# A change to a kernel

A Trainium2 kernel in raw Bass for eight cores. Each change is traced through the code before it is run; then its result is given, and at the end why.

## The inputs

From the reference program:

~~~python
D_MODEL = 1024
BATCH = 1
SEQ = 2048
DEPTH = 1
CONV_WIDTH = D_MODEL
CONV_K = 3
MLA_HEADS = 8
QK_NOPE = 128
QK_ROPE = 64
V_HEAD = 128
Q_LORA = 384
KV_LORA = 256
MLA_WIDTH = MLA_HEADS * V_HEAD
ROPE_THETA = 10000.0
Q_BLOCK = 128
EPS = 1e-6
_SEGMENTS = [CONV_WIDTH, CONV_WIDTH, CONV_WIDTH, CONV_WIDTH,
             Q_LORA, KV_LORA, QK_ROPE, MLA_WIDTH,
             D_MODEL, D_MODEL]
N_IN = int(sum(_SEGMENTS))
SPLIT_POINTS = [int(v) for v in np.cumsum(_SEGMENTS)[:-1]]
kernel_name = "hybrid_conv_mla_gated_merge"
_drawn_inputs = setup_inputs
def setup_inputs(seed: int = 0) -> dict:
    key = jax.random.key(seed)
    ks = jax.random.split(key, 20)
    f32 = jnp.float32
    def w(k, shape, fan_in):
        return jax.random.normal(k, shape, f32) * (fan_in ** -0.5)
    def gain(k, shape):
        return 1.0 + 0.01 * jax.random.normal(k, shape, f32)
    x = jax.random.normal(ks[0], (BATCH, SEQ, D_MODEL), f32)
    c = jax.random.normal(ks[1], (BATCH, D_MODEL), f32)
    positions = jnp.broadcast_to(jnp.arange(SEQ, dtype=jnp.int32)[None, :], (BATCH, SEQ))
    return {
        "x": x,
        "c": c,
        "positions": positions,
        "w_ada": w(ks[2], (DEPTH, D_MODEL, 3 * D_MODEL), D_MODEL) * 0.1,
        "b_ada": 0.01 * jax.random.normal(ks[3], (DEPTH, 3 * D_MODEL), f32),
        "g_pre": gain(ks[4], (DEPTH, D_MODEL)),
        "w_in": w(ks[5], (DEPTH, D_MODEL, N_IN), D_MODEL),
        "conv_w": w(ks[6], (DEPTH, CONV_K, CONV_WIDTH), CONV_K),
        "w_conv_out": w(ks[7], (DEPTH, CONV_WIDTH, D_MODEL), CONV_WIDTH),
        "g_q": gain(ks[8], (DEPTH, Q_LORA)),
        "w_uq": w(ks[9], (DEPTH, Q_LORA, MLA_HEADS * (QK_NOPE + QK_ROPE)), Q_LORA),
        "g_kv": gain(ks[10], (DEPTH, KV_LORA)),
        "w_ukv": w(ks[11], (DEPTH, KV_LORA, MLA_HEADS * (QK_NOPE + V_HEAD)), KV_LORA),
        "w_mla_out": w(ks[12], (DEPTH, MLA_WIDTH, D_MODEL), MLA_WIDTH),
        "w_out": w(ks[13], (DEPTH, D_MODEL, D_MODEL), D_MODEL),
        "g_post": gain(ks[14], (DEPTH, D_MODEL)),
    }
def setup_inputs(seed=0):
    import zlib
    import numpy as np
    out = dict(_drawn_inputs(seed))
    spreads = {}
    factors = {'b_ada': 5.474,
     'g_pre': 8.0,
     'g_q': 22.993,
     'w_uq': 6.15,
     'g_kv': 24.445,
     'w_ukv': 3.416,
     'w_mla_out': 3.444,
     'g_post': 64.0}
    for name, (base, spread) in spreads.items():
        noise = np.random.default_rng([zlib.crc32(name.encode()), seed]).standard_normal(out[name].shape)
        drawn = base * np.exp(spread * noise) if base else spread * noise
        out[name] = __import__('jax').numpy.asarray(drawn.astype(out[name].dtype))
    for name, factor in factors.items():
        out[name] = (out[name] * factor).astype(out[name].dtype)
    return out
~~~

## The kernel

This version passes the check below. Parts that the changes do not touch are left out, as marked.

~~~python
from contextlib import ExitStack
import numpy as np
import concourse.bass as bass
from concourse import mybir
CORES = 8
P = 128
SEQ, D = 2048, 1024
KD = D // P
SB = SEQ // P
RUN = P // CORES
OWN = SB * RUN
TB = OWN // P
CONV_K = 3
# ... lines 14 to 17 left out
HEADS, NOPE, ROPE, VD = 8, 128, 64, 128
HALF = ROPE // 2
Q_LORA, KV_LORA = 384, 256
KQ, KL = Q_LORA // P, KV_LORA // P
# ... lines 22 to 26 left out
CH = 512
# ... lines 28 to 34 left out
C_BADA = 0
C_GPRE = C_BADA + 3 * KD
C_GQ = C_GPRE + KD
C_CONV = C_GQ + KQ
C_GPOST = C_CONV + CONV_K * KD
C_ROW = C_GPOST + KD
N_CST = C_ROW + 1
# ... lines 42 to 64 left out
GKV_IN, HMASK_IN, INVF_IN = (D, KV_LORA), (D + KV_LORA, HALO), (D + KV_LORA + HALO, HALF)
# ... lines 66 to 70 left out
    at = START_LOADS.index
# ... lines 72 to 80 left out
def _unit(kind, i, tile=None):
    if tile is not None and tile not in W_TILES:
        W_TILES.append(tile)
        TILES.append(tile)
    UNITS.append((kind, i, W_TILES.index(tile) if tile is not None else None))
def _behind(*work):
    EXTRA.setdefault(len(UNITS) - 1, []).append(work)
def _plan():
    for b in range(SB):
        _unit("kv", b, ("xt", b))
    w1 = 0
    for j in range(KQ):
        _unit("qlat", j, ("w1", w1))
        w1 += 1
    stat = 0
    for i in range(KD):
        for kind in "vcbz":
            _unit(kind, i, ("w1", w1))
            w1 += 1
            if (kind, i) == ("c", 1):
                _unit("qss", 0)
# ... lines 102 to 104 left out
                TILES.append(("stat", stat))
                stat += 1
        if 1 <= i <= KL + 1:
            _unit("kvb", i - 1)
    for j in range(KD):
        _unit("ga", j, ("w1", w1 + j))
# ... lines 111 to 122 stand in the diff
        _behind("level", 2 * j, 2 * j + 2)
        if j in (5, 6):
            _unit("gg", j - 5)
        if j in (4, 6):
            _unit("kt", (j // 2 - 2, KL))
# ... lines 128 to 147 stand in the diff
            _behind("high", j // 3)
        if j in (4, 7):
            _behind("low", j // 3 - 1)
        if j in (1, 2, 4, 5, 7):
            first = {1: 4, 2: 6, 4: 8, 5: 10, 7: 12}[j]
            _behind("scale", first, first + 2)
        if j in (2, 3, 5, 6):
            _unit("kt", ((j - 2) // 3, (j - 2) % 3))
    for j in range(KD):
        _unit("zz", j, ("w1", w1 + j))
        if j == 0:
            _behind("scale", 14, 16)
        if j == 2:
            _behind("high", 3)
            _behind("low", 2)
        if j == 5:
# ... lines 164 to 174 stand in the diff
W_FINAL = len(W_TILES)
for _t in [("uv", i) for i in range(2)] + [("mo", i) for i in range(KD)] + [("wo", i) for i in range(KD)]:
    W_TILES.append(_t)
    TILES.append(_t)
UNIT_AT = {(kind, i): n for n, (kind, i, _) in enumerate(UNITS)}
TILE_AT = {t: s for s, t in enumerate(TILES)}
# ... lines 181 to 187 left out
DEEP_TO = TILE_AT[("w1", KQ + 5 * KD + 2)]
# ... lines 189 to 197 left out
for _kind, _i, _ in UNITS:
    if _kind == "qr":
        ROTARY[_i] = len(ROTARY)
def tile_width(t):
    kind = t[0]
    if kind in ("uq", "qr"):
        return 2 * Q_LORA
    return 1024
def latent_columns(i):
    n = ROPE if i == KL else P
# ... lines 208 to 272 left out
def build(nc, xo, xtok, pos, cst, crow, gkv, invf, hmask, wada, xall, xt, w1, kvw, uq, qr, uk, uv, mo, wo, out):
    with ExitStack() as ctx:
# ... lines 275 to 278 left out
        def at(name, kib, shape, dt=F32):
            return nc.alloc_sbuf_tensor_at(name, [P] + list(shape), dt, offset=base + int(kib * 1024))
        ones = at("ones", 0, [P])
        ident = at("ident", 0.5, [P])
        ident_b = at("ident_b", 1, [P], BF16)
        mask_b = at("mask_b", 1.25, [P], BF16)
        consts = at("consts", 1.5, [N_CST])
        ada = at("ada", 1.8125, [3 * KD])
        a_col = at("a_col", 1.90625, [KD])
        g_col = at("g_col", 1.9375, [KD])
# ... lines 289 to 299 left out
        k_gain = at("k_gain", 2.59375, [KL])
# ... lines 301 to 323 left out
        qn_hi = at("qn_hi", R, [KQ, OWN], F32R)
        qn_lo = at("qn_lo", R + 3, [KQ, OWN], F32R)
# ... lines 326 to 331 left out
        qd_hi = at("qd_hi", R, [HEADS, OWN], F32R)
        qd_lo = at("qd_lo", R + 8, [HEADS, OWN], F32R)
# ... lines 334 to 348 left out
        qt_hi = at("qt_hi", R, [KL, SB, HEADS, RUN], F32R)
        qt_lo = at("qt_lo", R + 16, [KL, SB, HEADS, RUN], F32R)
# ... lines 351 to 383 left out
        diag = at("diag", R + 28, [KD, P])
# ... lines 385 to 432 left out
        gate_done = sem("gate_done")
# ... lines 434 to 442 left out
        diag_ready = sem("diag_ready")
# ... lines 444 to 453 left out
        u_act = sem("u_act")
# ... lines 455 to 498 left out
        def bank(n):
            return psum[:, n % 8, :]
        def wait_free(eng, n):
            eng.wait_ge(p_free[n % 8], n // 8 + 1)
        def free(ins, n):
            ins.then_inc(p_free[n % 8], 1)
        def unit(*key):
            return UNIT_AT[key]
# ... lines 507 to 512 left out
        def w_buffer_free(eng, j):
# ... lines 514 to 520 left out
            elif f < 2:
                eng.wait_ge(f_full, (f + 1) * HEADS // 2)
            elif f < 2 + KD:
                eng.wait_ge(f_full, HEADS + f - 1)
# ... lines 525 to 544 left out
        def key_columns(k):
            half = 2 * D
# ... lines 547 to 551 left out
        def _(sp):
# ... lines 553 to 559 left out
            def load(s):
# ... lines 561 to 565 left out
                if RAW_BEFORE[s] is not None:
                    before = TILES[RAW_BEFORE[s]]
                    if before[0] == "gate":
                        sp.wait_ge(gate_done, before[1] + 1)
# ... lines 570 to 575 left out
            def load_rows():
                for row, (first, n) in ((gkv, GKV_IN), (hmask, HMASK_IN), (invf, INVF_IN)):
                    sp.dma_start(rows_in[0:1, first:first + n], row).then_inc(row_in, 16)
            def load_start(t):
# ... lines 580 to 582 left out
                elif kind == "kw":
                    for part in range(KL + 1):
                        _, part_i, width = latent_columns(part)
                        first = part_i.start + i * KD // 2 * width
# ... lines 587 to 594 left out
            for n, t in enumerate(START_LOADS):
                load_start(t)
                if n == 0:
                    sp.dma_start(consts[:], cst).then_inc(cst_in, 16)
                if n == 1:
                    load_rows()
            for s, t in enumerate(TILES):
# ... lines 602 to 607 left out
                if t == M_A_BEHIND:
                    for j in range(KD):
                        wait_free(sp, unit("ya", j))
                    sp.dma_start(m_a_d.ap(), m_a[:]).then_inc(ma_out, 16)
                if t == GATE_B_BEHIND:
                    for j in range(KD):
                        wait_free(sp, unit("gb", j))
# ... lines 615 to 625 left out
            for tb in range(TB):
# ... lines 627 to 629 left out
            sp.wait_ge(out_done, 16 * 2 * TB)
        def subtract(eng, out_, x, hi):
            return eng.tensor_tensor(out_, x, hi.bitcast(F32), ALU.subtract)
        def latents(heads, late):
            blocks = slice(OL_EARLY, SB) if late else slice(0, OL_EARLY)
            cols = slice(blocks.start * RUN, blocks.stop * RUN)
            return (o_lat[:, :, heads, blocks].rearrange("p a h b r -> p a h (b r)"),
                    ol_hi[:, :, heads, cols], ol_lo[:, :, heads, cols])
        def latents_low(eng, heads, part, signal):
            x, hi, lo = latents(heads, part == HEADS // 2)
            eng.wait_ge(ol_hi_r, part + 1)
            subtract(eng, lo, x, hi).then_inc(signal, 1)
        def two_heads(pair):
            return slice(2 * pair, 2 * pair + 2)
        @blk.gpsimd
        def _(pool):
            pool.memset(ones[:], 1.0).then_inc(ready, 1)
            pool.memset(ident[:], 0.0).then_inc(ready, 1)
            pool.memset(ident_b[:], 0.0).then_inc(ready, 1)
            pool.wait_ge(ready, 3)
            for m in (ident, ident_b):
                pool.affine_select(out=m[:], in_=m[:], compare_op=ALU.not_equal, fill=1.0, base=0,
                                   pattern=[[-1, P]], channel_multiplier=1).then_inc(ready, 1)
            pool.iota(iota_f[:], pattern=[[1, P]], base=0, channel_multiplier=0,
                      allow_small_or_imprecise_dtypes=True).then_inc(ready, 1)
            def angles(step):
# ... lines 656 to 667 left out
                elif step > 1:
                    turn = (2048.0, 1.0)[(step - 2) // TURN_STEPS]
                    s = (step - 2) % TURN_STEPS
                    if s == 0:
                        ins = pool.tensor_scalar(turns[:], ang[:], float(1.0 / (2.0 * np.pi * turn)), ROUND,
                                                 ALU.mult, ALU.add)
                    elif s == 1:
                        ins = pool.tensor_scalar(turns[:], turns[:], -ROUND, 1.0, ALU.add, ALU.mult)
                    elif s % 2 == 0:
                        ins = pool.tensor_scalar(part[:], turns[:], -TWO_PI[s // 2 - 1] * turn, 1.0, ALU.mult, ALU.mult)
                    else:
                        ins = pool.tensor_tensor(ang[:], ang[:], part[:], ALU.add)
                ins.then_inc(tab_step, 1)
            def key_level():
                pool.wait_ge(st_step, 5)
                wait_free(pool, unit("kvb", KL))
# ... lines 684 to 689 left out
            def key_turn(g):
# ... lines 691 to 693 left out
                if g == 0:
                    pool.wait_ge(tab_sin, 4)
                    pool.wait_ge(qn_lo_r, KQ)
# ... lines 697 to 703 left out
                if g >= 2:
                    pool.wait_ge(p_full, unit("kt", (g - 2, KL)) + 1)
# ... lines 706 to 710 left out
            def h_low(k):
                pool.wait_ge(hhi_ready, k + 1)
                subtract(pool, h_lo[:, k, :], h_f[:, k, :], h_hi[:, k, :]).then_inc(hlo_ready, 1)
            for k in range(KD):
                h_low(k)
            for step in range(TAB_STEPS):
                pool.wait_ge(p_full, unit("v", 0) + step + 1)
# ... lines 718 to 722 left out
        def _(act):
            act.wait_ge(ready, 1)
            act.activation(o_t[:, 0, 3:4], ones[:, 0:1], ACT.Sqrt)
            for f in range(2):
                act.wait_ge(c_full, f + 1)
                act.activation(c_row[:, f * CH:(f + 1) * CH], psum[:, 5 + f, :], ACT.Copy).then_inc(c_ready, 1)
            def prepare(t):
# ... lines 730 to 733 left out
                elif t in W_AT:
# ... lines 735 to 737 left out
                    act.activation(w_split(j)[0][:, 0:tile_width(t)], x, ACT.Copy).then_inc(whi, 1)
# ... lines 739 to 748 left out
            def own_rows(half):
                act.wait_ge(xr_ready, 1 + half)
                act.wait_ge(col_step, KD + 2)
                for k in range(half * KD // 2, (half + 1) * KD // 2):
                    act.activation(h_f[:, k, :], h_f[:, k, :], ACT.Identity, bias=ada[:, k:k + 1],
                                   scale=a_col[:, k:k + 1]).then_inc(hf_ready, 1)
                    act.wait_ge(hf_ready, k + 1)
                    act.activation(h_hi[:, k, :], h_f[:, k, :], ACT.Copy).then_inc(hhi_ready, 1)
            for kind, i in START_LOADS:
                if kind == "xt" and i < FIRST:
                    act.wait_ge(x_in[i], 16)
                    act.activation(x_hi[i][:], x_raw[i][:], ACT.Copy).then_inc(x_hi_r, 1)
# ... lines 761 to 763 left out
            for row, (first, n) in ((half_mask, HMASK_IN), (inv_f, INVF_IN)):
                act.activation(row[:], psum[:, 7, first - D:first - D + n], ACT.Copy).then_inc(c_ready, 1)
            act.activation(k_gain[:], psum[:, 7, 0:KL], ACT.Copy).then_inc(c_ready, 1)
# ... lines 767 to 770 left out
            def y_high(i):
                act.wait_ge(y_ready, i + 1)
                act.activation(y_hi[:, i, :], y_t[:, i % 2, :], ACT.Copy).then_inc(yhi_r, 1)
            def key_extra(what, first=0, end=0):
# ... lines 775 to 783 left out
                elif what == "scale":
                    act.wait_ge(lt_step, 5)
                    for b in range(first, end):
                        act.activation(lat[:, b, :], lat[:, b, :], ACT.Copy, scale=kv_t[:, 2, b:b + 1]).then_inc(lat_n, 1)
                elif what == "high":
                    blocks = slice(4 * first, 4 * first + 4)
                    act.wait_ge(lat_n, 4 * first + 4)
                    act.activation(kn_hi[:, blocks, :], lat[:, blocks, :], ACT.Copy).then_inc(kn_hi_r, 1)
            place = START - 1
            for n, (kind, i, _) in enumerate(UNITS):
# ... lines 794 to 802 left out
                elif kind == "v":
# ... lines 804 to 807 left out
                    if i >= 2:
                        wait_free(act, unit("c", i - 2))
                    act.activation(v_t[:, i % 2, 0:OWN], bank(n)[:, 0:OWN], ACT.Copy).then_inc(u_act, 1)
                    if i == 3:
                        for k in range(KQ):
                            act.wait_ge(qn_f, k + 1)
                            act.activation(qn_hi[:, k, :], q_lat[:, k, :], ACT.Copy).then_inc(qn_hi_r, 1)
                elif kind == "c" and i == KD - 1:
                    act.wait_ge(tab_step, TAB_STEPS)
                    act.activation(s_half[:], ang[:], ACT.Sin, scale=0.5).then_inc(tab_sin, 1)
# ... lines 818 to 820 left out
                elif kind in ("z", "zz"):
                    act.wait_ge(p_full, n + 1)
                    if kind == "zz" and i < 2:
                        wait_free(act, unit("z", KD - 2 + i))
                        act.wait_ge(rotated, 2 * TB)
                    elif i >= 2:
                        wait_free(act, unit(kind, i - 2))
                    if kind == "z" and i >= 2:
                        act.wait_ge(y_ready, i - 1)
                    act.activation(sg_t[:, i % 2, :], bank(n)[:, 0:OWN], ACT.Sigmoid).then_inc(u_act, 1)
                elif kind in ("ga", "gb"):
# ... lines 832 to 840 left out
                    free(act.activation(dst[:, i, :], bank(n)[:, 0:OWN], ACT.Sigmoid), n)
                elif kind == "gg":
                    act.wait_ge(p_full, n + 1)
                    free(act.activation(gg[:, i * CH:(i + 1) * CH], bank(n), ACT.Copy), n)
                elif kind == "kvb":
                    cols, _, width = latent_columns(i)
                    act.wait_ge(p_full, n + 1)
                    free(act.activation(kv_bias[:, cols], bank(n)[:, 0:width], ACT.Copy), n)
                elif kind == "kv":
                    if i == 6:
                        for half in range(2):
                            rows = slice(half * KD // 2, (half + 1) * KD // 2)
                            act.wait_ge(xo_in[half], 16)
# ... lines 854 to 860 left out
                elif kind == "kt":
                    g, a = i
                    cols = slice(g * CH, (g + 1) * CH)
                    dst = kT_hi[:, a, cols] if a < KL else kr_hi[:, cols]
                    act.wait_ge(p_full, n + 1)
                    act.activation(dst, bank(n), ACT.Copy).then_inc(u_act, 1)
                elif kind == "q":
# ... lines 868 to 874 stand in the diff
                    dst = qr_s[:, 8 * tb:8 * tb + 8, 4 * half:4 * half + 4, :].rearrange("p b h r -> p h b r")
                    src = bank(n).rearrange("p (h b r) -> p h b r", h=4, b=8)
                    for h in range(4):
# ... lines 878 to 888 stand in the diff
            def exponentials(u, first, end):
                for b, c, s_bank, off, w in CHUNKS[u][first:end]:
                    if c == 0:
                        act.wait_ge(nm_ready, b + 1)
                    if off == 0 and u >= 2:
                        act.wait_ge(t_full, P_LAST[u - 2] + 1)
                    act.activation(probs[:, u % 2, off:off + w], psum[:, s_bank, 0:w], ACT.Exp,
                                   bias=neg_max[:, b:b + 1], scale=SCALE,
                                   accum_out=row_sum[:, b, c:c + 1]).then_inc(s_free[s_bank], 1)
            exponentials(0, 0, len(CHUNKS[0]))
            for what, u, i in STEPS:
                if what == "turn":
# ... lines 901 to 905 left out
                    act.activation(pt_hi[:, g % 3, 0:w], psum[:, 4 + k % 2, 0:w], ACT.Copy).then_inc(pt_hi_r, 1)
                    if len(A_UNITS[u]) == 1:
                        exponentials(u, i + EXP_AHEAD, i + EXP_AHEAD + 1)
                    if u == len(A_UNITS) - 1:
# ... lines 910 to 912 left out
                        for pair in OL_PAIRS[i]:
                            x, hi, _ = latents(two_heads(pair), False)
                            act.activation(hi, x, ACT.Copy).then_inc(ol_hi_r, 1)
                        if i == HEADS // 2 - 1:
                            for f in range(F_EARLY):
                                prepare(W_TILES[W_FINAL + f])
                elif what == "out":
                    k = TURNS[what, u, i]
                    act.wait_ge(t_full, k + 1)
                    for a in range(KL):
                        ins = act.activation(o_lat[:, a, :, i, :],
                                             psum[:, 4 + k % 2, a * P:(a + 1) * P].rearrange("p (h r) -> p h r", r=RUN),
# ... lines 925 to 931 left out
            act.activation(hi, x, ACT.Copy).then_inc(ol_hi_r, 1)
            for f in range(F_EARLY, 4):
                prepare(W_TILES[W_FINAL + f])
            for h in range(HEADS):
                act.wait_ge(f_free[h % 4], h // 4 + 1)
                act.activation(o_hi[:, h, :], o_g[:, h, :], ACT.Copy).then_inc(og_hi_r, 1)
            prepare(W_TILES[W_FINAL + 4])
            for n in range(KD):
                prepare(W_TILES[W_FINAL + RING_F + n])
                act.wait_ge(m_ready, n + 1)
                act.activation(m_hi[:, n, :], m_a2[:, n, :], ACT.Copy).then_inc(m_hi_r, 1)
# ... lines 943 to 955 left out
        def _(dve):
            def newton(r, root, mean, step, done):
# ... lines 958 to 963 left out
                dve.scalar_tensor_tensor(out=r, in0=root, scalar=1.5, in1=r, op0=ALU.add, op1=ALU.mult).then_inc(step, 1)
# ... lines 965 to 967 left out
            dve.tensor_scalar(mask_b[:], iota_f[:], consts[:, C_ROW:C_ROW + 1], MASKED, ALU.is_gt, ALU.mult).then_inc(ready, 1)
            def modulation(t, column):
                x = tile_in(dve, t)
                dve.scalar_tensor_tensor(out=x, in0=x, scalar=1.0, in1=c_row[:], op0=ALU.mult, op1=ALU.mult,
                                         accum_out=ada[:, column:column + 1])\
                   .then_inc(ada_done if t[0] == "ada" else gate_done, 1)
            def prepare(t):
# ... lines 975 to 977 left out
                elif t in W_AT:
# ... lines 979 to 982 left out
                    subtract(dve, lo[:, cols], raw_tile(TILE_AT[t])[:, cols], hi[:, cols]).then_inc(wlo, 1)
            dve.tensor_scalar(scale_b[:], consts[:, C_BADA + KD:C_BADA + 2 * KD], 1.0, None, ALU.add).then_inc(col_step, 1)
            dve.wait_ge(col_step, 1)
            def tree():
                for half in range(2):
                    rows = squares[:, half * KD // 2:(half + 1) * KD // 2, :]
                    dve.wait_ge(sq_ready, half + 1)
                    dve.tensor_tensor(rows[:, 0:2, :], rows[:, 0:2, :], rows[:, 2:4, :], ALU.add).then_inc(sqs_ready, 1)
                    dve.wait_ge(sqs_ready, 2 * half + 1)
                    dve.tensor_tensor(rows[:, 0, :], rows[:, 0, :], rows[:, 1, :], ALU.add).then_inc(sqs_ready, 1)
                dve.wait_ge(sqs_ready, 4)
                dve.tensor_tensor(squares[:, 0, :], squares[:, 0, :], squares[:, KD // 2, :], ALU.add).then_inc(sqs_ready, 1)
            def own_root():
                dve.wait_ge(ss_ready, 1)
                dve.tensor_scalar(r_o[:, 0, :], psum[:, R_BANK, 0:len(EXT_AT)], 1.0 / D, EPS, ALU.mult, ALU.add).then_inc(ro_step, 1)
# ... lines 998 to 1008 left out
            def shift(first, end):
                for k in range(first, end):
                    modulation(("ada", KD + k), k)
                if end == KD:
                    dve.wait_ge(ada_done, 2 * KD)
                    dve.tensor_tensor(ada[:, 0:KD], ada[:, 0:KD], consts[:, C_BADA:C_BADA + KD], ALU.add).then_inc(col_step, 1)
# ... lines 1015 to 1022 left out
            for kind, i in START_LOADS:
                if kind == "xt" and i < FIRST:
                    dve.wait_ge(x_hi_r, i + 1)
                    subtract(dve, x_low[i][:], x_raw[i][:], x_hi[i][:]).then_inc(x_lo_r, 1)
# ... lines 1027 to 1039 left out
            def y_low(i):
                dve.wait_ge(yhi_r, i + 1)
                subtract(dve, y_lo[:, i, :], y_t[:, i % 2, :], y_hi[:, i, :]).then_inc(ylo_r, 1)
            def key_extra(what, first=0, end=0):
                if what == "level":
                    for b in range(first, end):
                        dve.scalar_tensor_tensor(out=lat[:, b, :], in0=lat[:, b, :], scalar=r_tok[:, b:b + 1],
                                                 in1=kv_bias[:, 0:KV_LORA], op0=ALU.mult, op1=ALU.add).then_inc(lat_a, 1)
                elif what == "mean":
                    dve.wait_ge(lat_sq, SB)
                    dve.tensor_scalar(kv_t[:, 0, :], kv_ss[:], 1.0 / KV_LORA, EPS, ALU.mult, ALU.add).then_inc(lt_step, 1)
# ... lines 1051 to 1053 left out
                elif what == "low":
                    blocks = slice(4 * first, 4 * first + 4)
                    dve.wait_ge(kn_hi_r, first + 1)
                    dve.wait_ge(p_full, unit("kt", (first, KL - 1)) + 1)
                    subtract(dve, kn_lo[:, blocks, :], lat[:, blocks, :], kn_hi[:, blocks, :]).then_inc(kn_lo_r, 1)
            place = START - 1
            for n, (kind, i, _) in enumerate(UNITS):
# ... lines 1061 to 1066 left out
                if kind == "v":
# ... lines 1068 to 1078 left out
                    if i == 4:
                        for k in range(KQ):
                            dve.wait_ge(qn_hi_r, k + 1)
                            subtract(dve, qn_lo[:, k, :], q_lat[:, k, :], qn_hi[:, k, :]).then_inc(qn_lo_r, 1)
                    if i >= 2:
                        wait_free(dve, unit("c", i - 2))
                    dve.wait_ge(u_act, ACT_UNITS[n])
                    free(dve.tensor_tensor(v_t[:, i % 2, OWN:EXT], bank(n)[:, OWN:EXT], half_mask[:], ALU.mult), n)
                elif kind == "c":
                    dve.wait_ge(p_full, n + 1)
                    wait_free(dve, unit("v", i))
# ... lines 1090 to 1097 left out
                    for tap in range(CONV_K):
# ... lines 1099 to 1102 left out
                        else:
                            dve.wait_ge(cv_step, 3 * i + tap)
                            dve.scalar_tensor_tensor(out=cv, in0=u, scalar=w_tap, in1=cv, op0=ALU.mult,
                                                     op1=ALU.add).then_inc(cv_step, 1)
                elif kind == "b":
                    dve.wait_ge(p_full, n + 1)
                    dve.wait_ge(cv_step, 3 * i + 3)
                    free(dve.tensor_tensor(cv_t[:, i % 2, :], x, cv_t[:, i % 2, :], ALU.mult), n)
                    if i >= 1:
                        y_low(i - 1)
                elif kind == "z":
                    dve.wait_ge(u_act, ACT_UNITS[n])
                    if i >= 2:
                        dve.wait_ge(ylo_r, i - 1)
                    free(dve.tensor_tensor(y_t[:, i % 2, :], x, sg_t[:, i % 2, :], ALU.mult), n)
                    wait_free(dve, n)
                    wait_free(dve, unit("b", i))
# ... lines 1120 to 1124 left out
                elif kind == "ga" and i == 4:
                    dve.wait_ge(stat_done, SB)
                    dve.tensor_scalar(st_t[:, 0, :], x_ss[:], 1.0 / D, EPS, ALU.mult, ALU.add).then_inc(st_step, 1)
                elif kind == "ga" and i == 6:
                    dve.wait_ge(st_root, 1)
                    newton(r_tok[:], st_t[:, 1, :], st_t[:, 0, :], st_step, 1)
                    wait_free(dve, unit("kvb", KL))
                elif kind == "ga" and i == 1:
                    dve.wait_ge(tab_sin, 2)
                    dve.scalar_tensor_tensor(out=cos_t[:], in0=s_half[:], scalar=-2.0, in1=s_half[:],
                                             op0=ALU.mult, op1=ALU.mult).then_inc(tab_sin, 1)
# ... lines 1136 to 1152 stand in the diff
                elif kind == "zz":
                    dve.wait_ge(u_act, ACT_UNITS[n])
                    free(dve.tensor_tensor(zgate[:, i, :], x, sg_t[:, i % 2, :], ALU.mult), n)
                elif kind == "qss":
                    dve.wait_ge(p_full, n + 1)
                    free(dve.tensor_scalar(r_q[:, 0, :], x, 1.0 / Q_LORA, EPS, ALU.mult, ALU.add), n)
# ... lines 1159 to 1177 left out
                        shift(6, 8)
                elif kind == "kt":
                    g, a = i
                    cols = slice(g * CH, (g + 1) * CH)
                    hi, lo = (kT_hi[:, a, cols], kT_lo[:, a, cols]) if a < KL else (kr_hi[:, cols], kr_lo[:, cols])
                    dve.wait_ge(u_act, ACT_UNITS[n])
# ... lines 1184 to 1190 stand in the diff
                    q2 = x.rearrange("p (h d) -> p h d", h=4)[:, :, HALF:ROPE]
                    c, s_ = (t[:, SB + tb, :].unsqueeze(1).to_broadcast([P, 4, HALF]) for t in (cos_t, sin_t))
                    dve.wait_ge(p_full, n + 1)
                    dve.wait_ge(rotated, ROTARY[i])
                    dve.tensor_tensor(rt[:, 0], q1, c, ALU.mult)
                    dve.tensor_tensor(rt[:, 1], q2, s_, ALU.mult)
                    dve.tensor_tensor(rt[:, 2], q1, s_, ALU.mult)
                    free(dve.tensor_tensor(rt[:, 3], q2, c, ALU.mult), n)
                    wait_free(dve, n)
                    if half:
                        dve.wait_ge(p_full, unit("qrt", (tb, 0)) + 1)
                    for d in range(2):
                        dve.tensor_tensor(q_rope[tb][:, :, d * ROPE:d * ROPE + HALF], rt[:, 0], rt[:, 1], ALU.subtract)
                        ins = dve.tensor_tensor(q_rope[tb][:, :, d * ROPE + HALF:(d + 1) * ROPE], rt[:, 2], rt[:, 3], ALU.add)
                    ins.then_inc(rotated, 1)
                elif kind == "qrt":
                    tb, half = i
                    dve.wait_ge(u_act, ACT_UNITS[n])
                    rows = slice(ROPE, P)
                    src = bank(n).rearrange("p (h b r) -> p h b r", h=4, b=8)
                    dst = qr_s[:, 8 * tb:8 * tb + 8, 4 * half:4 * half + 4, :].rearrange("p b h r -> p h b r")
                    for h in range(4):
# ... lines 1213 to 1222 stand in the diff
            maxima = [0]
            def row_maximum(u, i):
                b, c, s_bank, _, w = CHUNKS[u][i]
                dve.wait_ge(s_full, CHUNK_N[b, c] + 1)
                dve.tensor_reduce(row_max[:, b, c:c + 1], psum[:, s_bank, 0:w], AX.X, ALU.max).then_inc(mx_step, 1)
# ... lines 1228 to 1238 left out
            def normalise(b):
# ... lines 1240 to 1242 left out
                dve.tensor_reduce(total[:, b:b + 1], row_sum[:, b, 0:b // 4 + 1], AX.X, ALU.add).then_inc(iv_step, 1)
# ... lines 1244 to 1251 left out
            for what, u, i in STEPS:
                if what == "scores":
                    row_maximum(u + 1, i)
                elif what == "turn":
# ... lines 1256 to 1258 left out
                    subtract(dve, pt_lo[:, g % 3, 0:w], psum[:, 4 + k % 2, 0:w], pt_hi[:, g % 3, 0:w]).then_inc(t_free[k % 2], 1)
# ... lines 1260 to 1266 left out
            def gated_low(h):
                dve.wait_ge(og_hi_r, h + 1)
                subtract(dve, o_lo[:, h, :], o_g[:, h, :], o_hi[:, h, :]).then_inc(og_lo_r, 1)
# ... lines 1270 to 1284 left out
            def merged_low(n):
                dve.wait_ge(m_hi_r, n + 1)
                subtract(dve, m_lo[:, n, :], m_a2[:, n, :], m_hi[:, n, :]).then_inc(m_lo_r, 1)
            for n in range(KD):
                prepare(W_TILES[W_FINAL + RING_F + n])
                dve.wait_ge(f_full, HEADS + n + 1)
                dve.wait_ge(og_lo_r, HEADS)
# ... lines 1292 to 1295 left out
                dve.tensor_tensor(m_a2[:, n, :], m_a2[:, n, :], e_t[:, n, :], ALU.add).then_inc(m_ready, 1)
# ... lines 1297 to 1302 left out
            for tb in range(TB):
                st = lambda n: o_t[:, tb, n:n + 1]
                def gained(f):
                    half = slice(f * CH, (f + 1) * CH)
                    dve.wait_ge(o_sq_r, 2 * tb + f + 1)
                    dve.tensor_tensor(o_fin[:, tb, half], psum[:, 2 * tb + f, :], gg[:, half], ALU.mult).then_inc(o_gained, 1)
                dve.wait_ge(o_sq_r, 2 * tb + 1)
                dve.tensor_scalar(st(0), o_ss[:, tb, 0:1], 1.0 / D, EPS, ALU.mult, ALU.add).then_inc(o_step, 1)
# ... lines 1311 to 1313 left out
                dve.scalar_tensor_tensor(out=st(0), in0=o_ss[:, tb, 1:2], scalar=1.0 / D, in1=st(0), op0=ALU.mult,
                                         op1=ALU.add).then_inc(o_step, 1)
# ... lines 1316 to 1319 left out
                for f in range(2):
                    half = slice(f * CH, (f + 1) * CH)
                    dve.scalar_tensor_tensor(out=o_fin[:, tb, half], in0=o_fin[:, tb, half], scalar=st(2),
                                             in1=x_own[:, tb, half], op0=ALU.mult, op1=ALU.add).then_inc(o_done, 1)
        @blk.tensor
        def _(pe):
            def passes(out_, a, b, start, stop):
                pe.matmul(out_, a[0], b[1], start=start, stop=False)
                pe.matmul(out_, a[1], b[0], start=False, stop=False)
                return pe.matmul(out_, a[0], b[0], start=False, stop=stop)
# ... lines 1330 to 1334 left out
            for a in range(KL):
                first = GKV_IN[0] + a * P
                pe.matmul(psum[:, 7, a:a + 1], rows_in[0:1, first:first + P], ones[0:1, 0:1], start=True, stop=True,
                          skip_group_check=True)
            first = HMASK_IN[0]
# ... lines 1340 to 1357 left out
            def columns(pair, k, n=P):
                return tuple(x[:, k * n:(k + 1) * n] for x in pair)
# ... lines 1360 to 1366 left out
            for n, (kind, i, j) in enumerate(UNITS):
# ... lines 1368 to 1385 left out
                if kind in ("qlat", "v", "c", "b", "z", "ga", "zz", "gb"):
                    width = EXT if kind in "vc" else OWN
                    for k in range(KD):
                        ins = passes(o[:, 0:width], columns(w, k), (h_hi[:, k, 0:width], h_lo[:, k, 0:width]),
                                     k == 0, k == KD - 1)
                elif kind == "ya":
                    for k in range(KD):
                        if i == 0:
                            pe.wait_ge(ylo_r, k + 1)
                        ins = passes(o[:, 0:OWN], columns(w, k), (y_hi[:, k, :], y_lo[:, k, :]), k == 0, k == KD - 1)
                elif kind == "qss":
                    for k in range(KQ):
                        wait_free(pe, unit("qlat", k))
                        ins = pe.matmul(o[:, 0:OWN], ones[:], q_sq[:, k, :], start=k == 0, stop=k == KQ - 1)
                elif kind == "gg":
                    pe.wait_ge(diag_ready, 3)
                    for k in range(4):
                        ins = pe.matmul(o[:, k * P:(k + 1) * P], ones[:], diag[:, 4 * i + k, :], start=True, stop=True,
# ... lines 1404 to 1411 left out
                elif kind == "kv":
                    for k in range(KD):
                        ins = passes(o[:, 0:KVW], columns(w, k), (kw_hi[:, k, :], kw_lo[:, k, :]), k == 0, k == KD - 1)
                elif kind == "kt":
                    g, a = i
                    if a < KL:
                        pe.wait_ge(lat_n, 4 * g + 4)
                    else:
                        pe.wait_ge(key_turned, g + 1)
                    for b in range(4):
                        src = lat[:, 4 * g + b, a * P:(a + 1) * P] if a < KL else k_rope[:, g % 2, b, :]
                        ins = pe.transpose(o[:, b * P:(b + 1) * P], src, ident[:])
# ... lines 1424 to 1432 stand in the diff
                    for k in range(KQ):
                        ins = passes(o[:, 0:OWN], (qn_hi[:, k, toks], qn_lo[:, k, toks]), columns(w, k, 256), k == 0,
                                     k == KQ - 1)
                elif kind == "qrt":
                    tb, half = i
                    pe.wait_ge(rotated, ROTARY[i] + 1)
# ... lines 1439 to 1447 stand in the diff
            pe.wait_ge(kn_lo_r, SB // 4)
            for what, u, i in STEPS:
                if what == "scores":
                    b, c, s_bank, _, w = CHUNKS[u + 1][i]
                    cols = slice(c * CH, c * CH + w)
                    o = psum[:, s_bank, 0:w]
# ... lines 1454 to 1456 left out
                    for a in range(KL):
                        passes(o, (qt_hi[:, a, b].rearrange("p h r -> p (h r)"), qt_lo[:, a, b].rearrange("p h r -> p (h r)")),
# ... lines 1459 to 1467 left out
                elif what == "turn":
# ... lines 1469 to 1471 left out
                    for m, (b, key, off) in enumerate(GROUPS[u][i]):
# ... lines 1473 to 1475 left out
                        ins = pe.transpose(psum[:, 4 + k % 2, m * P:(m + 1) * P], probs[:, u % 2, off:off + P], ident[:])
# ... lines 1477 to 1501 left out
            for h in range(HEADS):
                j = W_FINAL + h // 4
                split_ready(j)
                if h in (0, HEADS // 2):
                    pe.wait_ge(ol_lo_r, HEADS // 2 + 1 + h // (HEADS // 2))
# ... lines 1507 to 1576 left out
        "uq": tiles(heads_q[:, :, :NOPE].reshape(Q_LORA, HEADS * NOPE)).reshape(4, 2, P, Q_LORA)
# ... lines 1578 to 1589 left out
        at = _np.concatenate([own, _np.maximum(halo, 0)])
# ... lines 1591 to 1610 left out
~~~

## The check

Each version is built for the chip and then run in the instruction-level simulator with its race detector on. The run must end, and the outputs must be finite and agree with the reference within bounds. A version can fail by a data race, a semaphore race, a deadlock, NaN or inf, wrong values, a read of memory that it has not written, or a refusal by the build. The simulator fills memory that was never written with NaN and refuses most reads of bytes that still belong to an earlier tile.

## Change 1, to the kernel above

~~~diff
--- before.py
+++ after.py
@@ -111,12 +111,11 @@
         if stat < SB:
             TILES.append(("stat", stat))
             stat += 1
-        if j in (1, 4):
+        if j in (1, 2, 4, 5):
+            _unit("qr", ((j - 1) % 3, j // 4), ("qr", j // 4))
+        if j in (3, 6):
             for tb in range(TB):
-                _unit("qr", (tb, j // 4), ("qr", j // 4))
-        if j in (2, 5):
-            for tb in range(TB):
-                _unit("qrt", (tb, j // 5))
+                _unit("qrt", (tb, j // 6))
     w1 += KD
     for j in range(KD):
         _unit("ya", j, ("w1", w1 + j))
@@ -128,20 +127,18 @@
         if j >= 1:
             _behind("square", 2 * j - 2, 2 * j)
     w1 += KD
-    for h in range(HEADS):
-        _unit("q", h, ("uq", h // 2))
-        if h == 0:
+    for pair in range(HEADS // 2):
+        _unit("q", pair, ("uq", pair))
+        if pair == 0:
             _behind("square", SB - 2, SB)
-        if h == 2:
+        if pair == 1:
             _behind("mean")
-        if h == 4:
+        if pair == 2:
             _behind("root")
-        if h == 5:
-            _behind("scale", 0, 2)
-        if h == 7:
-            _behind("scale", 2, 4)
-        if h in (1, 6):
-            _unit("kt", (2 + h // 6, KL))
+        if pair == 3:
+            _behind("scale", 0, 4)
+        if pair in (0, 2):
+            _unit("kt", (2 + pair // 2, KL))
     for j in range(KD):
         _unit("gb", j, ("w1", w1 + KD + j))
         if j in (0, 3, 6):
@@ -164,11 +161,10 @@
             _behind("low", 3)
         if j in (0, 1, 3, 4):
             _unit("kt", (2 + j // 3, j % 3))
-    half = HEADS // 2
-    for first in (0, half):
+    for first in (0, HEADS // 4):
         for a in range(KL):
-            for h in range(first, first + half):
-                _unit("qt", (h, a), ("uk", h // 4))
+            for pair in range(first, first + HEADS // 4):
+                _unit("qt", (pair, a), ("uk", pair // 2))
 _plan()
 M_A_BEHIND, GATE_B_BEHIND = ("w1", KQ + 7 * KD + 1), ("w1", KQ + 6 * KD + 5)
 POS_BEHIND = ("w1", 8)
@@ -868,7 +864,7 @@
                     act.wait_ge(p_full, n + 1)
                     if i == 0:
                         act.wait_ge(wlo, DEEP_LAST - FIRST + 1)
-                    act.activation(qd_hi[:, i, :], bank(n)[:, 0:OWN], ACT.Copy).then_inc(u_act, 1)
+                    act.activation(qd_hi[:, two_heads(i), :], bank(n).rearrange("p (h t) -> p h t", h=2), ACT.Copy).then_inc(u_act, 1)
                 elif kind == "qrt":
                     tb, half = i
                     act.wait_ge(p_full, n + 1)
@@ -878,11 +874,11 @@
                         ins = act.activation(dst[:, h], src[:, h], ACT.Copy)
                     ins.then_inc(u_act, 1)
                 elif kind == "qt":
-                    h, a = i
+                    pair, a = i
                     act.wait_ge(p_full, n + 1)
                     if i == (0, 0):
                         act.wait_ge(gb_out, 16)
-                    act.activation(qt_hi[:, a, :, h, :], bank(n)[:, 0:OWN].rearrange("p (b r) -> p b r", r=RUN),
+                    act.activation(qt_hi[:, a, :, two_heads(pair), :], bank(n).rearrange("p (h b r) -> p b h r", h=2, r=RUN),
                                    ACT.Copy, scale=k_gain[:, a:a + 1]).then_inc(u_act, 1)
                 for work in EXTRA.get(n, []):
                     key_extra(*work)
@@ -1136,17 +1132,16 @@
                     dve.wait_ge(tab_sin, 3)
                     dve.tensor_scalar(cos_t[:], cos_t[:], 1.0, None, ALU.add).then_inc(tab_sin, 1)
                     dve.wait_ge(tab_sin, 4)
+                    dve.wait_ge(gate_done, KD)
+                    dve.tensor_tensor(g_col[:], ada[:, 2 * KD:], consts[:, C_BADA + 2 * KD:C_BADA + 3 * KD],
+                                      ALU.add).then_inc(diag_ready, 1)
+                    dve.wait_ge(diag_ready, 1)
+                    dve.tensor_tensor(g_col[:], g_col[:], consts[:, C_GPOST:C_GPOST + KD], ALU.mult).then_inc(diag_ready, 1)
+                    dve.wait_ge(diag_ready, 2)
+                    for k in range(KD):
+                        ins = dve.tensor_scalar(diag[:, k, :], ident[:], g_col[:, k:k + 1], None, ALU.mult)
+                    ins.then_inc(diag_ready, 1)
                 elif kind == "ya":
-                    if i == 3:
-                        dve.wait_ge(gate_done, KD)
-                        dve.tensor_tensor(g_col[:], ada[:, 2 * KD:], consts[:, C_BADA + 2 * KD:C_BADA + 3 * KD],
-                                          ALU.add).then_inc(diag_ready, 1)
-                        dve.wait_ge(diag_ready, 1)
-                        dve.tensor_tensor(g_col[:], g_col[:], consts[:, C_GPOST:C_GPOST + KD], ALU.mult).then_inc(diag_ready, 1)
-                        dve.wait_ge(diag_ready, 2)
-                        for k in range(KD):
-                            ins = dve.tensor_scalar(diag[:, k, :], ident[:], g_col[:, k:k + 1], None, ALU.mult)
-                        ins.then_inc(diag_ready, 1)
                     dve.wait_ge(p_full, n + 1)
                     wait_free(dve, unit("ga", i))
                     free(dve.tensor_tensor(m_a[:, i, :], x, gate_a[:, i, :], ALU.mult), n)
@@ -1184,7 +1179,8 @@
                     free(subtract(dve, lo, bank(n), hi), n)
                 elif kind == "q":
                     dve.wait_ge(u_act, ACT_UNITS[n])
-                    free(subtract(dve, qd_lo[:, i, :], x, qd_hi[:, i, :]), n)
+                    free(subtract(dve, qd_lo[:, two_heads(i), :], bank(n).rearrange("p (h t) -> p h t", h=2),
+                                  qd_hi[:, two_heads(i), :]), n)
                 elif kind == "qr":
                     tb, half = i
                     q1 = x.rearrange("p (h d) -> p h d", h=4)[:, :, 0:HALF]
@@ -1213,10 +1209,12 @@
                         ins = subtract(dve, dst[rows, h], src[rows, h], dst[rows, h])
                     free(ins, n)
                 elif kind == "qt":
-                    h, a = i
+                    pair, a = i
                     dve.wait_ge(u_act, ACT_UNITS[n])
-                    free(dve.scalar_tensor_tensor(out=qt_lo[:, a, :, h, :], in0=x.rearrange("p (b r) -> p b r", r=RUN),
-                                                  scalar=k_gain[:, a:a + 1], in1=qt_hi[:, a, :, h, :].bitcast(F32),
+                    free(dve.scalar_tensor_tensor(out=qt_lo[:, a, :, two_heads(pair), :],
+                                                  in0=bank(n).rearrange("p (h b r) -> p b h r", h=2, r=RUN),
+                                                  scalar=k_gain[:, a:a + 1],
+                                                  in1=qt_hi[:, a, :, two_heads(pair), :].bitcast(F32),
                                                   op0=ALU.mult, op1=ALU.subtract), n)
                 for work in EXTRA.get(n, []):
                     key_extra(*work)
@@ -1424,9 +1422,10 @@
                 elif kind == "q":
                     if i == 0:
                         pe.wait_ge(qn_lo_r, KQ)
-                    for k in range(KQ):
-                        c = KQ * (i % 2) + k
-                        ins = passes(o[:, 0:OWN], columns(w, c), (qn_hi[:, k, :], qn_lo[:, k, :]), k == 0, k == KQ - 1)
+                    for half in range(2):
+                        for k in range(KQ):
+                            ins = passes(o[:, half * OWN:(half + 1) * OWN], columns(w, KQ * half + k),
+                                         (qn_hi[:, k, :], qn_lo[:, k, :]), k == 0, k == KQ - 1)
                 elif kind == "qr":
                     tb, _ = i
                     toks = slice(tb * P, (tb + 1) * P)
@@ -1439,9 +1438,12 @@
                     for h in range(4):
                         ins = pe.transpose(o[:, h * P:(h + 1) * P], q_rope[tb][:, h, :], ident[:])
                 elif kind == "qt":
-                    h, a = i
-                    wait_free(pe, unit("q", h))
-                    ins = passes(o[:, 0:OWN], columns(w, KL * (h % 4) + a), (qd_hi[:, h, :], qd_lo[:, h, :]), True, True)
+                    pair, a = i
+                    wait_free(pe, unit("q", pair))
+                    for half in range(2):
+                        h = 2 * pair + half
+                        ins = passes(o[:, half * OWN:(half + 1) * OWN], columns(w, KL * (h % 4) + a),
+                                     (qd_hi[:, h, :], qd_lo[:, h, :]), True, True)
                 ins.then_inc(p_full, 1)
             for n in range(N_UNITS - 8, N_UNITS):
                 wait_free(pe, n)
~~~

### Trace

1. The hunks, in order.
   - `_plan`, `ga` loop: `qr` units move to j = 1, 2, 4, 5 and `qrt` to j = 3, 6. This touches unit numbers, banks n % 8 and tiles `("qr", 0..1)`.
   - `_plan`, `q`: eight head units become four pair units on `("uq", pair)`. The `square`, `mean`, `root` and `scale` work and `kt (2|3, KL)` are re-hung.
   - `_plan`, `qt`: sixteen units become eight, on tiles `("uk", pair // 2)`.
   - ScalarE: `qd_hi` and `qt_hi` are written two heads at a time from a 512-column bank.
   - VectorE: the `diag` block moves from `ya` 3 into a `ga` branch. `qd_lo` and `qt_lo` are written by pairs, the latter through a `scalar_tensor_tensor`.
   - TensorE: two half-bank groups per `q` and `qt` unit.

2. Rotary indices. `_unit("qr", ((j - 1) % 3, j // 4), ...)` gives j=1 → (0,0), j=2 → (1,0), j=4 → (0,1), j=5 → (1,1). `j // 6` gives `qrt` half 0 at j=3 and half 1 at j=6. `ROTARY` still numbers 0, 1, 2, 3. Could the second half overwrite `q_rope[0]` before it is turned? `qr (0,1)` waits `p_full, unit("qrt", (tb, 0)) + 1`, and that unit now precedes it at j=3. `qrt (1,1)` waits `rotated` ≥ 4, reached by `qr (1,1)` at j=5. This order holds.

3. Weight tiles. `_unit` appends a tile at first use, so the W order stays ga1, qr0, ga2, and later ga4, qr1, ga5. Tile qr0 is now last used after ga2's tile is first used. Could a buffer be refilled too soon? The deciding lines of `w_buffer_free` are left out; nothing printed shows a release before the last unit. In the `uq` and `uk` phases each tile's units stay consecutive in W order.

4. `q` matmuls. OWN = 16·16 = 256, so the halves are columns 0..255 and 256..511: 512 fp32, 2048 bytes, one bank. `columns(w, KQ * half + k)` reads chunks 0..2 and then 3..5 of `tile_width` 768. Does the second half's `start` damage the first? The Trainium skill's PSUM page says `first_mm` clears the whole bank's bits but not the data. Half 0 has had its k = 2 matmul by then, so nothing accumulates on it afterwards. Half 1 starts by overwriting its own columns. One `p_full` increment sits on the last matmul, and the skill's TensorE page states that matmuls complete in program order. The values stand.

5. `qt` matmuls. For pair 0, h = 0 and 1; for pair 3, h = 6 and 7, chunks `KL * (h % 4) + a` = 4+a and 6+a of uk1, which matches `pair // 2` = 1. `wait_free(pe, unit("q", pair))` waits on the free that follows `qd_lo` for both heads. The ScalarE write of `qd_hi` precedes that subtraction through `u_act`. Both halves are ready before they are read.

6. Bank counts. Each merged unit has one `free` on VectorE, so `p_free[n % 8]` still rises once per unit. The tail waits `range(N_UNITS - 8, N_UNITS)`, now exactly the eight `qt` units, and covers all eight banks once.

7. Re-hung key work. `square` ends at pair 0, `mean` is at pair 1, `root` at 2 and `scale 0..4` at 3. `scale` waits `lt_step` 5, which follows from `root` one unit earlier. `high 0` in `gb` waits `lat_n` 4, issued before it on the same queue. `kt (2, KL)` follows pair 0; its pool work waits on `kt (0, KL)`, placed at `ya` 4. No cycle appears in the printed waits.

8. The `diag` move. The hunk begins directly after the `ga and i == 1` lines, so the block runs at ga 1, after `tab_sin` 4. It waits `gate_done` ≥ KD = 8, which VectorE itself raises in `modulation`. Are all eight gate tiles prepared before ga 1? The tile insertion lines 102 to 104 and the preparation lines 1061 to 1066 are left out, so this stays open without a printed contradiction. The storage `R + 28` holds 8·128·4 = 4096 bytes; earlier tenants are left out too. The reader `gg` waits `diag_ready` 3 at `ya` 5, and `diag` is written first.

9. Pair copies on ScalarE. `qt_hi[:, a, :, two_heads(pair), :]` is [128, 16, 2, 16]. The source `"p (h b r) -> p b h r"` steps b by 16, h by 256 and r by 1: three free dimensions. The `qd_hi` pattern has two, and its source and destination are both contiguous across 512 columns. The new values land at the right heads.

10. The new VectorE operand on `qt`. `in0=bank(n).rearrange("p (h b r) -> p b h r", h=2, r=RUN)` has steps 16, 256, 1 with counts 16, 2, 16. Can it be folded? h and r do not merge (16·1 ≠ 256), and b and h do not merge (2·256 ≠ 16). It needs three free dimensions. The output steps 128, 16, 1 do fold to 16 × 32, but the first input does not. Before, `in0` was 256 contiguous elements and the output two dimensions.

11. Does `scalar_tensor_tensor` have room for that? The Trainium skill's VectorE operand page gives `s3s3d3_tt`, three 3-D patterns, and says it has no immediates. Step 10's instruction also carries three tensors, plus a pointer scalar `k_gain[:, a:a + 1]` and a second op. The layout with three 3-D patterns leaves no place for an immediate, so a form with a scalar operand and three tensors points to shorter patterns. Every other printed `scalar_tensor_tensor` uses at most two free dimensions (`lat[:, b, :]`, `ada` columns, `cos_t`, `o_fin` halves). The three-dimensional printed case, `latents_low`, is a `tensor_tensor`. The skill does not state the limit for this instruction; the inference is from the layout's lack of space.

12. `subtract` on `qd_lo` is a `tensor_tensor` with [128, 2, 256], folded to 512 contiguous. It takes one PSUM input and one SBUF input, as the rules allow.

13. Weighing. Schedules, counts and values trace correctly where printed. The gate preparation and the storage under `diag` are possible but unshown hazards. The `qt` residual asks a scalar-carrying three-tensor instruction for an unfoldable three-dimensional input, and that would be met on every schedule, when the kernel is built. The forecast is a refusal by the build, with real uncertainty because the exact encoding limit is inferred.

Verdict before the run: the build refuses it (chance of passing: 32 in 100).

### Result

The version was refused by the build.

~~~text
AssertionError: scalar_tensor_tensor: in0 lowers to [[4096, 128], [16, 16], [256, 2], [1, 16]], which has 3 free dimensions of more than one element; the compiler back end takes at most two besides the partition dimension (contiguous dimensions merge: slice or rearrange the operand so that they do, or issue one scalar_tensor_tensor per outer index) (the compiler back end: "ScalarTensorTensor instruction requires 2D or 3D inputs")
  line 1609, in kernel: build(nc, out=out, **args)
  line 951, in build: @blk.vector
  line 1214, in _: free(dve.scalar_tensor_tensor(out=qt_lo[:, a, :, two_heads(pair), :],
~~~

## Trying a fix

Steps 10 and 11 found this fault: the refused `in0` `[16, 16], [256, 2], [1, 16]` on `qt_lo` is their unfoldable operand, and the message gives the limit of two. A repair needs one `scalar_tensor_tensor` per head, with `free` on the second.

~~~diff
--- before.py
+++ after.py
@@ -1212,9 +1212,10 @@
                     pair, a = i
                     dve.wait_ge(u_act, ACT_UNITS[n])
-                    free(dve.scalar_tensor_tensor(out=qt_lo[:, a, :, two_heads(pair), :],
-                                                  in0=bank(n).rearrange("p (h b r) -> p b h r", h=2, r=RUN),
-                                                  scalar=k_gain[:, a:a + 1],
-                                                  in1=qt_hi[:, a, :, two_heads(pair), :].bitcast(F32),
-                                                  op0=ALU.mult, op1=ALU.subtract), n)
+                    for h in range(2 * pair, 2 * pair + 2):
+                        src = bank(n)[:, h % 2 * OWN:(h % 2 + 1) * OWN].rearrange("p (b r) -> p b r", r=RUN)
+                        ins = dve.scalar_tensor_tensor(out=qt_lo[:, a, :, h, :], in0=src, scalar=k_gain[:, a:a + 1],
+                                                       in1=qt_hi[:, a, :, h, :].bitcast(F32),
+                                                       op0=ALU.mult, op1=ALU.subtract)
+                    free(ins, n)
                 for work in EXTRA.get(n, []):
                     key_extra(*work)
~~~

Each `in0` is now 256 contiguous columns, and `qt_hi` and `qt_lo` keep two free dimensions, as before the change. One `free` per unit keeps the `p_free` counts, and `qrt` already signals only its last instruction. The refusal came before any run, so it may hide the open points of step 8: `gate_done` at `ga` 1 and the storage under `diag`. Both rest on left-out lines, so a pass is likely but not assured. Chance of passing: 68 in 100.

The patched version passed the check.

The run confirms that one `scalar_tensor_tensor` per head on 256 columns cures the fault; the patched version was not run on a chip. "A repair needs one `scalar_tensor_tensor` per head" is too strong: the message also allows one instruction per outer index, here one per block `b`. Reordering `in0` alone would not do, since with the heads outermost `qt_lo` and `qt_hi` would have three free dimensions that do not merge. The pairing of this VectorE residual is given up, so eight `qt` units issue sixteen such instructions; the rest of the change stays. The check reported nothing at step 8's open points.

## Why change 1 failed

The deciding rule comes from the message: `scalar_tensor_tensor` takes at most two free dimensions of more than one element besides the partition dimension, counted after contiguous ones merge. Before the change `in0` was one head, `x.rearrange("p (b r) -> p b r", r=RUN)`, whose 256 columns are contiguous, and `qt_lo[:, a, :, h, :]` and its `qt_hi` partner had two, so the instruction stayed within the rule.

On a chip. The build refuses this version, so no program exists and nothing reaches a chip.

The trace in hindsight. The forecast was right. Step 10 decided it, with the steps and counts written out. Step 11 reached the limit by inference from `s3s3d3_tt`, a layout the skill page gives as three 3-D patterns without immediates; the message states the limit of two. One slip, which did not touch the verdict: step 7 places `root` one unit before `scale`, but `kt (3, KL)` is appended between the `q` units of pairs 2 and 3, so `root` lies two units earlier; the order that the step argues from still holds. Steps 3 and 8 rested on left-out lines (`w_buffer_free`, the gate preparation, earlier tenants of `diag`); the refusal does not settle them, while the patched version keeps both changes and passed the check.

To carry over. When a change adds or reshapes an operand dimension of a `scalar_tensor_tensor`, write out steps and counts of every tensor operand, merge what is contiguous, and check that at most two free dimensions of more than one element remain.
